# A change to a kernel

A Trainium2 kernel in Tile. Each change is traced through the code before it is run; then its result is given, and at the end why.

## The inputs

From the reference program:

~~~python
D_MODEL = 1024
BATCH = 1
SEQ = 512
DEPTH = 2
D_MIX = D_MODEL
HG_HEADS = 4
HG_DK = 128
HG_DV = 128
HG_W = HG_HEADS * HG_DV
HG_CHUNK = 64
NSA_HEADS = 8
NSA_KV_HEADS = 2
NSA_DH = 64
NSA_G = NSA_HEADS // NSA_KV_HEADS
NSA_W = NSA_HEADS * NSA_DH
KV_W = NSA_KV_HEADS * NSA_DH
CMP_BLOCK = 32
CMP_STRIDE = 16
CMP_HIDDEN = 128
SLC_BLOCK = 64
SLC_TOPK = 16
SLC_Q_BLOCK = 64
WINDOW = 512
Q_BLOCK = 128
FORCE_SCORE = 1e4
ROPE_THETA = 500000.0
ROPE_DIM = NSA_DH // 4
PLE_DIM = 256
RMS_EPS = 1e-6
IN_SPLITS = (HG_W,) * 5 + (NSA_W,) + (KV_W,) * 6 + (3 * NSA_HEADS, NSA_W)
IN_COLS = 5 * HG_W + NSA_W + 6 * KV_W + 3 * NSA_HEADS + NSA_W
MEM_LEN = 256
CONV_WIDTH = 256
CONV_K = 3
RET_HEADS = 4
RET_QK_DIM = 64
RET_V_DIM = 128
RET_CHUNK = 128
RET_QK = RET_HEADS * RET_QK_DIM
RET_V = RET_HEADS * RET_V_DIM
ROPE_BASE = 10000.0
SG_GROUPS = 4
SG_GROUP_DIM = 64
SG_WIDTH = SG_GROUPS * SG_GROUP_DIM
SG_CHUNK = 128
N_BRANCH = 3
XA_HEADS = 4
XA_HEAD_DIM = D_MODEL // XA_HEADS
def setup_inputs(seed=0):
    out = dict(first_inputs(seed))
    for name, value in second_inputs(seed + 1).items():
        if name != "x":
            out[name + "_2"] = value
    return out
def setup_inputs(seed=0):
    import zlib
    import numpy as np
    out = dict(_drawn_inputs(seed))
    spreads = {}
    factors = {'hgrn_onorm_g': 3.812,
     'nsa_qnorm_g': 8.0,
     'nsa_knorm_g': 8.0,
     'cmp_pe': 4.693,
     'ple_norm_g': 4.327,
     'ret_gn_2': 7.25,
     'sg_ln_2': 8.0,
     'norm_xa_2': 8.0,
     'norm_mem_2': 8.0,
     'norm_ffn_2': 2.951,
     'final_norm_2': 2.854}
    for name, (base, spread) in spreads.items():
        noise = np.random.default_rng([zlib.crc32(name.encode()), seed]).standard_normal(out[name].shape)
        drawn = base * np.exp(spread * noise) if base else spread * noise
        out[name] = __import__('jax').numpy.asarray(drawn.astype(out[name].dtype))
    for name, factor in factors.items():
        out[name] = (out[name] * factor).astype(out[name].dtype)
    return out
~~~

## The kernel

This version passes the check below. Parts that the changes do not touch are left out, as marked.

~~~python
import numpy as np
from contextlib import ExitStack
import concourse.bass as bass
import concourse.tile as tile
from concourse import mybir
from concourse._compat import with_exitstack
FT = mybir.dt.float32
FR = mybir.dt.float32r
BF = mybir.dt.bfloat16
U8 = mybir.dt.uint8
AF = mybir.ActivationFunctionType
OP = mybir.AluOpType
AX = mybir.AxisListType.X
L = 2
T = 512
D = 1024
KT = 8
TT = 4
M = 256
EPS = 1e-6
FGROUPS = (8, 7, 7)
FOFF = (0, 8, 15)
HF, HI, HQ = 512, 1024, 0
HGO, HZ = 1536, 2048
NQ = 2560
KCM, VCM, KSL, VSL, KWN, VWN = 3072, 3200, 3328, 3456, 3584, 3712
NG, NZ = 3840, 3864
PAIR = np.concatenate([np.r_[j * 64:(j + 1) * 64, (j + 4) * 64:(j + 5) * 64] for j in range(4)])
GCOL = np.array([b * 8 + hd * 4 + j for j in range(4) for b in range(3) for hd in range(2)])
RDIM = np.concatenate([np.r_[0:16, 32:48], np.r_[16:32, 48:64]])
RPERM = np.concatenate([h * 64 + RDIM for h in range(4)])
# ... lines 32 to 70 left out
def fm(w):
    k, n = w.shape
    return w.reshape(k // 128, 128, n).transpose(1, 0, 2).reshape(128, -1)
def w_arrays(a):
    w1, w2 = a["w_in"], a["w_in_2"]
    def cols(l, c, n=128):
        return w1[l][:, c:c + n]
# ... lines 78 to 107 left out
        def c2(nm, n, perm=None):
            w = w2[l][:, W2_IN[nm]:W2_IN[nm] + n]
            return w if perm is None else w[:, perm]
# ... lines 111 to 140 left out
LATE = 2
LEVELS = (64, 32, 16, 8, 4, 2, 1)
def consts():
# ... lines 144 to 172 left out
    c["ncos"], c["nsin"] = np.tile(cos, (2, 1)), np.tile(sin, (2, 1))
    inv = (f32(10000.0) ** (-np.arange(32, dtype=f32) / f32(32))).astype(f32)
    ang = (pos[:, None] * inv[None, :]).astype(f32)
    rc, rs = np.cos(ang).T, np.sin(ang).T
# ... lines 177 to 180 left out
    c["rcos"], c["rsin"] = np.tile(cos, (2, 1)), np.tile(sin, (2, 1))
# ... lines 182 to 190 left out
CORDER = ("ident", "causal", "cmask", "lm", "lt", "lmask", "blk2", "ncos", "nsin",
          "rcos", "rsin", "decay", "zeta", "xi", "cd", "tril")
CWIDTH = dict(ident=128, causal=128, cmask=256, lm=768, lt=256, lmask=448, blk2=2,
              ncos=512, nsin=512, rcos=512, rsin=512, decay=512, zeta=4, xi=256, cd=2, tril=128)
COFF = {}
# ... lines 196 to 199 left out
CTOTAL = _o
PORDER = (("norm_g", 8), ("ple", 8), ("nmix", 8), ("nxa", 8), ("nmem", 8), ("nffn", 8), ("onorm", 1), ("qg", 1),
          ("kg", 3), ("pe", 64), ("cw2", 128), ("conv", 6), ("rgn", 4))
POFF = {}
# ... lines 204 to 208 left out
PTOTAL = _o + 8
def params(a):
    def colw(v):
        return v.reshape(-1, 128).T
    def two(v):
        return np.concatenate([v, v])[:, None]
    out = []
    for nm, _ in PORDER:
        for l in range(L):
# ... lines 218 to 227 left out
            elif nm == "pe":
                out.append(np.concatenate([np.tile(a["cmp_pe"][l, s].T, (2, 1)) for s in range(2)], axis=1))
# ... lines 230 to 237 left out
def tiles_t(x):
    return np.ascontiguousarray(x.T.reshape(-1, 128, x.shape[0]).transpose(1, 0, 2))
# ... lines 240 to 263 left out
HALVES = (slice(0, 64), slice(64, 128))
class Norm:
    def __init__(self, k, n=T, wait=1, rows=False):
        self.k, self.n, self.acc, self.done = k, n, k.nacc, 0
        if rows:
            k.lent = [0, 0] + [1] * rows
            self.done = 1
            self.rc_ = None
        if wait is not None:
            k.mid = [lambda: None] * wait + [lambda: self.to(1), lambda: self.to(2)]
    def to(self, step):
        if self.done < 1 <= step:
            self.rc_ = self.k.norm_cols(self.acc, self.n)
            self.done = 1
        if self.done < 2 <= step:
            self.rs_ = self.k.norm_rows(self.rc_, self.n) if self.rc_ is not None else self.k.norm_all(self.acc)
            self.done = 2
    def get(self, i):
        self.to(i)
        return self.rs_ if i == 2 else self.rc_[:, :, 0]
    rs = property(lambda self: self.get(2))
    rc = property(lambda self: self.get(1))
class Kern:
    def __init__(self, ctx, tc, w, x, p, mem, prm, cst, sgw, rows, out):
        self.tc, self.nc = tc, tc.nc
        self.w, self.x, self.p, self.mem, self.prm_d, self.cst_d, self.sgw_d, self.rows_d, self.out = w, x, p, mem, prm, cst, sgw, rows, out
        pool = lambda name, **k: ctx.enter_context(tc.tile_pool(name=name, **k))
        self.cp = self.bp = pool("cst", bufs=1)
        self.wp = pool("wts", bufs=1)
        self.ap = pool("act", bufs=1)
        self.sp = pool("small", bufs=1)
        self.ps = pool("psum", bufs=1, space=bass.MemoryType.PSUM)
# ... lines 296 to 299 left out
        self.split_i = 0
        self.raw, self.hl = {}, {}
        self.n = 0
    def slot(self, name="a", dt=FT):
        return self.ap.tile([128, 512], dt, name=name, tag="a", bufs=self.NSLOT)
    def yslot(self, name="y", dt=FR):
        return self.ap.tile([128, 512], dt, name=name, tag="a", bufs=self.NSLOT)
    def small(self, shape, name="sm", dt=FT, bufs=8):
        return self.sp.tile(shape, dt, name=name, tag=f"{name}", bufs=bufs)
    LIN, XB = 2, 6
    lent = []
    def lin_bank(self):
        if self.lent and self.lent.pop(0):
            return self.xbank("lin_" + self.lname)
        return self.ps.tile([128, 512], FT, name="lin_" + self.lname, tag="lin", bufs=self.LIN)
    def tm_bank(self):
        if self.LIN >= 4:
            return self.lin_bank()
        return self.ps.tile([128, 512], FT, name="lin_" + self.lname, tag="xb", bufs=self.XB)
    def xbank(self, name="xb"):
        return self.ps.tile([128, 512], FT, name=name, tag="xb", bufs=self.XB)
    NSLOT = 41
    RAW, HLB = 4, 2
    def load_ahead(self, upto, parts=1):
        while self.dma_i < min(len(self.plan), upto):
            i = self.dma_i
            key, n = self.plan[i]
            t = self.wp.tile([128, 1024], FT, name="wraw", tag="wraw", bufs=self.RAW)
            src = self.w[int(self.woff[i]):int(self.woff[i]) + 128 * n].rearrange("(p n) -> p n", p=128)
            self.raw[i] = t
            self.dma_i += 1
            m = n // parts
            for o in range(0, n, m):
                self.nc.sync.dma_start(t[:, o:o + m], src[:, o:o + m])
                yield
    def load_to(self, upto):
        for _ in self.load_ahead(upto):
            pass
    def ahead(self):
        with self.tc.high_priority(offset=None if self.wi else 0):
            self._ahead()
    def _ahead(self):
        self.load_to(self.wi + self.RAW + 1)
        while self.split_i < min(self.dma_i, self.wi + self.HLB):
# ... lines 344 to 349 left out
            h = self.wp.tile([128, 1024], FR, name="whi", tag="whi", bufs=self.HLB)
            lo = self.wp.tile([128, 1024], FR, name="wlo", tag="wlo", bufs=self.HLB)
            m = n if i else n // 2
            for o in range(0, n, m):
                c = slice(o, o + m)
                self.nc.scalar.activation(h[:, c], t[:, c], AF.Copy)
                eng = self.nc.gpsimd if key[0] in ("nz","hgo","hz") else self.nc.vector
                eng.tensor_tensor(lo[:, c], t[:, c], h[:, c].bitcast(FT), op=OP.subtract)
            self.hl[i] = (h, lo)
    def chunk(self, key, shape):
        self.ahead()
        i = self.wi
        assert self.plan[i][0] == key, (self.plan[i], key)
        self.wi += 1
        self.lname = f"{key[0]}{key[1]}"
        n = self.plan[i][1]
        f = lambda t: t[:, :n].rearrange("p (k c) -> p k c", c=shape)
        if key[0] == "cw1":
            return f(self.raw.pop(i))
        h, lo = self.hl.pop(i)
        return f(h), f(lo)
    fill = iter(())
    def pump(self, n=1):
        for _ in range(n):
            next(self.fill, None)
    mid = []
    def tick(self):
        if self.mid:
            self.mid.pop(0)()
    def acc_fm(self, ps, wh, wl, xs, n=T, first=True, last=True):
        mm = self.nc.tensor.matmul
        for k, (xh, xl) in enumerate(xs):
            a, b = first and k == 0, last and k == len(xs) - 1
            mm(ps[:, :n], lhsT=wh[:, k, :], rhs=xh[:, :n], start=a, stop=False)
            mm(ps[:, :n], lhsT=wh[:, k, :], rhs=xl[:, :n], start=False, stop=False)
            mm(ps[:, :n], lhsT=wl[:, k, :], rhs=xh[:, :n], start=False, stop=b)
    def lin_steps(self, key, xs, n=T):
        wh, wl = self.chunk(key, 128)
        ps = self.lin_bank()
        h = len(xs) // 2
        self.acc_fm(ps, wh[:, :h], wl[:, :h], xs[:h], n, last=False)
        self.tick()
        yield
        self.acc_fm(ps, wh[:, h:], wl[:, h:], xs[h:], n, first=False)
        self.tick()
        return ps
    def lin_fm(self, key, xs, n=T):
        steps = self.lin_steps(key, xs, n)
        try:
            while True:
                next(steps)
        except StopIteration as e:
            return e.value
    def lin_tm(self, keys, ncol, xs, ntt=TT):
        mm = self.nc.tensor.matmul
# ... lines 405 to 419 left out
        return pss
    def split(self, src, name="y", scale=None):
        h, lo = self.yslot(name + "h"), self.yslot(name + "l")
        self.nc.scalar.activation(h, src, AF.Copy)
        self.nc.vector.tensor_tensor(lo, src, h.bitcast(FT), op=OP.subtract)
        return h, lo
    def stacked(self, src, name):
        xs = [self.yslot(name) for _ in range(2)]
        for x, (a, b) in zip(xs, (HALVES, HALVES[::-1])):
            self.nc.scalar.activation(x[a], src[a], AF.Copy)
            self.nc.vector.tensor_tensor(x[b], src[a], x[a].bitcast(FT), op=OP.subtract)
        return xs
    def norm_begin(self, g, warm=6):
        self.warm_at = warm
        self.ng, self.nacc, self.xs = g, None, []
    def norm_sq(self, k):
        self.sumsq(self.h[k], k == 0, 512, k >= 5)
        if k == self.warm_at:
            self.warm(self.nacc)
    def warm(self, after):
        self.nc.scalar.activation(self.small([128, 1], "warm", bufs=2), after[:, :1], AF.Sqrt, scale=0.0, bias=self.eps)
    def norm_tile(self, k, m=512):
        nc = self.nc
        h, g = self.h[k], self.ng[:, k:k + 1]
        xh = self.ap.tile([128, 512], FR, name="xh", tag="xh", bufs=8)
        xl = self.ap.tile([128, 512], FR, name="xl", tag="xl", bufs=8)
        for o in range(0, 512, m):
            c = slice(o, o + m)
            nc.scalar.activation(xh[:, c], h[:, c], AF.Copy, scale=g)
            nc.vector.scalar_tensor_tensor(xl[:, c], h[:, c], g, xh[:, c].bitcast(FT), op0=OP.mult, op1=OP.subtract)
        self.xs.append((xh, xl))
    def norm_full(self, k, N):
        t = self.slot("xn")
        self.nc.vector.scalar_tensor_tensor(t, self.h[k], self.ng[:, k:k + 1], N.rs, op0=OP.mult, op1=OP.mult)
        xh = self.ap.tile([128, 512], FR, name="xh", tag="xh", bufs=8)
        xl = self.ap.tile([128, 512], FR, name="xl", tag="xl", bufs=8)
        self.nc.scalar.activation(xh, t, AF.Copy)
        self.nc.vector.tensor_tensor(xl, t, xh.bitcast(FT), op=OP.subtract)
        return xh, xl
    def sumsq(self, h, first, n, late=False):
        nc = self.nc
        sq = self.slot("sq")
        nc.scalar.activation(sq[:, :n], h[:, :n], AF.Square)
        if first:
            self.nacc = sq
        else:
            acc = self.slot("nacc")
            eng = nc.vector if late else nc.gpsimd
            eng.tensor_tensor(acc[:, :n], self.nacc[:, :n], sq[:, :n], op=OP.add)
            self.nacc = acc
    def rsqrt(self, out, ps, scale):
        nc = self.nc
        nc.scalar.activation(out, ps, AF.Sqrt, scale=scale, bias=self.eps[:out.shape[0]])
        nc.vector.reciprocal(out, out)
    def norm_cols(self, acc, n):
        nt = n // 128
        ps = self.xbank("nps")
        for t in range(nt):
            self.nc.tensor.matmul(ps[:, 2 * t:2 * t + 2], lhsT=acc[:, t * 128:(t + 1) * 128], rhs=self.ones[:, :2],
                                  start=True, stop=True)
        rc = self.small([128, 4, 2], "rc", bufs=3)
        self.rsqrt(rc[:, :nt], ps[:, :2 * nt].rearrange("p (t u) -> p t u", u=2), 1.0 / D)
        return rc
    def norm_all(self, acc):
        ps = self.xbank("nps")
        self.total(ps, self.split(acc, "nacc"))
        rs = self.ap.tile([128, 512], FT, name="rs", tag="rs", bufs=2)
        self.rsqrt(rs, ps, 1.0 / D)
        return rs
    def total(self, ps, sq, ones=None):
        for i, x in enumerate(sq):
            self.nc.tensor.matmul(ps, lhsT=ones or self.ones_r, rhs=x, start=i == 0, stop=i == 1)
    def norm_rows(self, rc, n):
        ps = self.spread([rc[:, t, 0:1] for t in range(n // 128)])
        rs = self.ap.tile([128, 512], FT, name="rs", tag="rs", bufs=2)
        self.nc.scalar.activation(rs[:, :n], ps[:, :n], AF.Copy)
        return rs
    def evac(self, ps, rs, name="e"):
        t = self.slot(name)
        self.nc.vector.tensor_tensor(t, ps, rs, op=OP.mult)
        return t
    def start(self):
        nc = self.nc
        self.ones = self.cp.tile([128, 128], FT, name="ones")
# ... lines 504 to 509 left out
        g0 = self.cp.tile([128, KT], FT, name="g0")
        self.prm = self.cp.tile([128, PTOTAL], FT, name="prm")
        ahead = self.load_ahead(4, 2)
        nc.sync.dma_start(g0, self.prm_d[:, POFF["norm_g"][0]:POFF["norm_g"][0] + KT])
        for k in range(KT):
            h = self.cp.tile([128, 512], FT, name=f"h{k}")
# ... lines 516 to 528 left out
        self.ones_r = self.cp.tile([128, 128], FR, name="ones_r")
        nc.vector.tensor_copy(self.ones_r, self.ones)
        self.eps = self.cp.tile([128, 1], FT, name="eps")
        nc.vector.memset(self.eps, EPS)
        self.c = {}
        def load(nm, dt=FT, eng=None):
            n = CWIDTH[nm]
            src = self.cst_d[:, COFF[nm]:COFF[nm] + n]
            if dt == FT:
                t = self.bp.tile([128, n], FT, name="c_" + nm)
                nc.sync.dma_start(t, src)
            else:
                t = self.bp.tile([128, n], dt, name="c_" + nm)
# ... lines 542 to 550 left out
        self.identb = self.cp.tile([128, 128], BF, name="identb")
        nc.vector.tensor_copy(self.identb, self.ident)
        self.qg = self.cp.tile([128, L], FT, name="qg8")
        nc.vector.tensor_scalar(self.qg, self.P("qg"), 0.125, None, op0=OP.mult)
        self.og = self.cp.tile([128, L], FT, name="og4")
        nc.vector.tensor_scalar(self.og, self.P("onorm"), 0.25, None, op0=OP.mult)
        self.rg = self.cp.tile([128, L * 4], FT, name="rg2")
        nc.vector.tensor_scalar(self.rg, self.P("rgn"), 0.5, None, op0=OP.mult)
    def P(self, nm, l=None):
        o, c = POFF[nm]
        if l is None:
            return self.prm[:, o:o + c * L]
        return self.prm[:, o + l * c:o + (l + 1) * c]
    def first_consts(self, pool):
        self.bp = pool
        for nm, dt in (("lm", FR), ("lt", FR), ("lmask", U8), ("causal", BF), ("cmask", BF)):
            self.load(nm, dt)
        for nm in ("blk2", "ncos", "nsin"):
            self.load(nm)
    def second_consts(self, pool):
        self.bp = pool
        for nm in ("rcos", "rsin", "decay", "zeta", "xi", "cd", "tril"):
            self.load(nm)
    def first(self, l):
        nc = self.nc
        N = Norm(self)
# ... lines 577 to 583 left out
        def begin():
            wh, wl = self.chunk(("wout", l, 0), 128)
            ps = self.lin_bank()
            self.gy.append(self.split(gate[3], "y"))
            ys = self.gy + self.yn
            self.acc_fm(ps, wh[:, :7], wl[:, :7], ys, last=False)
            part.extend((ps, wh, wl, ys))
# ... lines 591 to 606 left out
        N = Norm(self, rows=2)
        xs = self.xs
        self.norm_begin(self.P("norm_g", 1) if l == 0 else self.P("nmix", 0), None)
        def pg(m, ps):
            z = self.evac(ps, N.rs, "pg")
            nc.scalar.activation(z, z, AF.Tanh, scale=0.5)
            if m == 7:
                self.warm(z)
            nc.vector.scalar_tensor_tensor(z, z, 1.0, pp[m], op0=OP.add, op1=OP.mult)
            nc.vector.tensor_tensor(self.h[m], self.h[m], z, op=OP.add)
            self.norm_sq(m)
        ps = [self.lin_fm(("wpg", l, m), xs) for m in range(2)]
        for m in range(8):
            pg(m, ps[m] if m < 2 else self.lin_fm(("wpg", l, m), xs))
        for m in range(8):
            self.norm_tile(m)
    def first_fill(self, l, xs, gate):
        nc = self.nc
        lin = self.lin_steps
        ks, sqs = [], []
        st = self.small([128, 6, 4, 2], "qkst", bufs=1)
        self.rq = st
        self.kh = self.ap.tile([128, 2, 2, 512], FR, name="kh", tag="kh", bufs=1)
        self.kl = self.ap.tile([128, 2, 512], FR, name="kl", tag="kl", bufs=1)
        def norm_in(i):
            ps = self.xbank("qst")
            self.stat_cols(ps, sqs[i], 0, self.c["blk2"])
            nc.vector.tensor_copy(st[:, i], ps[:, :8].rearrange("p (t h) -> p t h", h=2))
        def norm_all():
            f = st.rearrange("p i t h -> p (i t h)")
            self.rsqrt(f, f, 1.0 / 64)
        def norm_out(i):
            e = self.slot("half")
            nc.vector.tensor_copy(e.rearrange("p (t h d) -> p t h d", h=2, d=64),
                                  st[:, 4 + i, :, :, None].to_broadcast([128, 4, 2, 64]))
            ps = self.spread([e[:, t * 128:(t + 1) * 128] for t in range(TT)])
            k = ks[i]
            nc.vector.tensor_tensor(k, k, ps, op=OP.mult)
            for hd, (a, b) in enumerate((HALVES, HALVES[::-1])):
                nc.scalar.activation(self.kh[a, hd, i], k[a], AF.Copy)
                nc.scalar.activation(self.kh[b, hd, i], k[a], AF.Copy)
                nc.vector.tensor_tensor(self.kl[a, i], k[a], self.kh[a, hd, i].bitcast(FT), op=OP.subtract)
        def gate_in(nm, i):
            ps = yield from lin((nm, l, i), xs)
            t = self.slot("th")
            nc.scalar.activation(t, ps, AF.Tanh, scale=0.5)
            if nm == "hgo":
                nc.gpsimd.tensor_scalar(t, t, 1.0, None, op0=OP.add)
                es.append(t)
                return
            nc.vector.scalar_tensor_tensor(t, t, 1.0, ps, op0=OP.add, op1=OP.mult)
            if nm == "nz":
                self.nzg.append(t)
                return
            nc.gpsimd.tensor_tensor(t, t, es[i], op=OP.mult)
            for c in range(4):
                s = slice(c * 128, (c + 1) * 128)
                nc.gpsimd.tensor_tensor(t[:, s], t[:, s], self.O[c][:, i * 128:(i + 1) * 128], op=OP.mult)
            gate.append(t)
            if i == 1:
                px.extend(self.split(s, "p") for s in pin)
            if i:
                self.gy.append(self.split(gate[i - 1], "y"))
        self.q0, self.q1, self.nzg, self.pp = [], [], [], []
        es, px, pin, rs = [], [], [], []
        def rotated(i):
            if i < 4:
                self.q1.append(self.stacked(rs[i], "q1"))
            else:
                ks.append(rs[i])
        for i in range(6):
            ps = yield from lin(("nq", l, i) if i < 4 else (("ksl", "kwn")[i - 4], l), xs)
            sq = self.slot("qsq")
            nc.scalar.activation(sq, ps, AF.Square)
            sqs.append(sq)
            q = self.slot("q")
            g = self.qg[:, l:l + 1] if i < 4 else self.P("kg", l)[:, i - 3:i - 2]
            nc.scalar.activation(q, ps, AF.Copy, scale=g)
            rs.append(self.rope(q))
            if i < 4:
# ... lines 687 to 691 left out
        small = [lambda: (norm_in(5), rotated(5)), norm_all]
        small += [lambda i=i: norm_out(i) for i in range(2)]
        def cmp(t):
            if t < TT:
                self.nsa_cmp(t, 0)
            if t:
                self.nsa_cmp(t - 1, 1)
# ... lines 699 to 719 left out
    def ple(self, l, px, i):
        wh, wl = self.chunk(("wpp", l, i), 128)
        for m in range(4):
            ps = self.lin_bank()
            self.acc_fm(ps, wh[:, m * 2:m * 2 + 2], wl[:, m * 2:m * 2 + 2], px)
            t = self.slot("pp")
            self.nc.scalar.activation(t, ps, AF.Copy, scale=0.5)
            self.pp.append(t)
            if m % 2:
                yield m
    def hgrn_in(self, l, xs, N):
# ... lines 731 to 735 left out
        for t in range(TT):
            fl = self.slot("fl")
            nc.scalar.activation(fl, pf[t], AF.Copy, scale=N.rc[:, t:t + 1])
            self.kt.append(fl)
        cm = [self.evac(self.lin_fm((nm, l), xs), N.rs, "cm") for nm in ("kcm", "vcm")]
# ... lines 741 to 746 left out
        for t in range(TT):
            v = self.slot("V")
            nc.scalar.activation(v, pv[t], AF.Copy, scale=N.rc[:, t:t + 1])
            self.V.append(v)
        pv = self.lin_tm([("vtm", l, i) for i in range(3)], 280, xs)
# ... lines 752 to 761 left out
        self.hq = []
        for h, todo in enumerate(((0,), (0, 1), (0, 1), ())):
            ps = self.lin_fm(("hq", l, h), xs)
            self.hq.append(self.slot("hq"))
# ... lines 766 to 769 left out
    def forget(self, l):
# ... lines 771 to 783 left out
        for t in range(TT):
            lsig, fl = ln1[t], fls[t]
            nc.vector.scalar_tensor_tensor(lsig, fl, 0.0, lsig, op0=OP.min, op1=OP.subtract)
            nc.vector.tensor_tensor(fl, lsig, fl, op=OP.subtract)
            with self.tc.issue_after(last.ins):
                e = nc.scalar.activation(fl, fl, AF.Exp)
# ... lines 790 to 816 left out
    def hgrn_mix(self, l):
        nc = self.nc
        mm = nc.tensor.matmul
# ... lines 820 to 825 left out
        def chunk_split(c):
            lfs[c] = self.stacked(self.lf[c], "lf")
        def chunk_in(c):
            lf = lfs.pop(c)
            kt = self.kt[c]
            kq = self.ap.tile([128, 4, 320], FT, name="kq", tag="kq", bufs=2)
# ... lines 832 to 873 left out
        def scores(c, h, Es):
# ... lines 875 to 878 left out
            for i, hs in enumerate(LEVELS[:-1]):
                E = Es[i // 4][:, i % 4 * 128:i % 4 * 128 + 128]
# ... lines 881 to 894 left out
        def chunk_out(c, S):
            lf, kq, kd, ebl, A, qb = cs.pop(c)
            V = self.V[c]
# ... lines 898 to 921 left out
        E = {0: levels(0, 0)}
        S = None
        for i, (c, h) in enumerate(units):
# ... lines 925 to 930 left out
            if h == 0 and c:
                S = chunk_out(c - 1, S)
# ... lines 933 to 936 left out
    DEEP = 2
    APUMP = tuple(map(int, "001111111010011101101111"))
    HPUMP = (1,) * 16
    def stat_cols(self, ps, sq, o, rhs):
        n = rhs.shape[1]
        for t in range(TT):
            self.nc.tensor.matmul(ps[:, (o + t) * n:(o + t + 1) * n], lhsT=sq[:, t * 128:(t + 1) * 128], rhs=rhs,
                                  start=True, stop=True)
    def squares(self, ps, st, name):
        o, sq = self.slot(name), self.slot("sq")
        self.nc.scalar.activation(o, ps, AF.Copy)
        for i in range(4):
            s = slice(i * 128, (i + 1) * 128)
            self.nc.scalar.activation(sq[:, s], o[:, s], AF.Square, accum_out=st[:, i:i + 1])
        return o
    def scaled(self, o, r, eng):
        o3 = o.rearrange("p (i e) -> p i e", i=4)
        eng.tensor_tensor(o3, o3, r[:, :, None].to_broadcast([128, 4, 128]), op=OP.mult)
        return o
    def turned(self, o):
        ps = self.xbank("spr")
        for i in range(4):
            s = slice(i * 128, (i + 1) * 128)
            self.nc.tensor.transpose(ps[:, s], o[:, s], self.ident)
        return ps
    def stat_inv(self, ps, n, scale, name):
        r = self.small([128, 16], name, bufs=2)
        self.rsqrt(r[:, :n], ps[:, :n], scale)
        return r
    def spread(self, cols):
        ps = self.xbank("spr")
        for t, c in enumerate(cols):
            c = c if c.shape[1] == 128 else c.to_broadcast([128, 128])
            self.nc.tensor.transpose(ps[:, t * 128:(t + 1) * 128], c, self.ident)
        return ps
    def hgrn_out(self, l, c):
        if c == 0:
            assert len(self.O) == 4
            self.rsqrt(self.ost, self.ost, 1.0 / 128)
            for i in range(4):
                self.scaled(self.O[i], self.ost[:, i * 4:i * 4 + 4], self.nc.gpsimd)
        ps = self.turned(self.O[c])
        self.nc.scalar.activation(self.O[c], ps, AF.Copy, scale=self.og[:, l:l + 1])
    ROT = [(i + 8) % 16 if i < 16 else i for i in range(32)]
    ROT2 = [(i + 16) % 32 for i in range(32)]
    def rope(self, q, tab="n", rot=None):
        nc = self.nc
        sh = self.slot("sh")
        nc.vector.stream_shuffle(sh, q, rot or self.ROT)
        o = self.slot("rp")
        nc.gpsimd.tensor_tensor(o, q, self.c[tab + "cos"], op=OP.mult)
        nc.gpsimd.tensor_tensor(sh, sh, self.c[tab + "sin"], op=OP.mult)
        nc.gpsimd.tensor_tensor(o, o, sh, op=OP.add)
        return o
    def compress(self, l, s, cm):
        nc = self.nc
        mm = nc.tensor.matmul
        pe = self.P("pe", l)[:, s * 32:(s + 1) * 32]
        kk = []
        for x in range(2):
# ... lines 997 to 1000 left out
            for kv in range(2):
                src = cm[kv * 64:kv * 64 + 64].rearrange("p (b i u) -> p b i u", i=8, u=2)
                for par in range(2):
                    pr = slice(par * 64, par * 64 + 64)
                    b = pe[kv * 64:kv * 64 + 64, x * 16:x * 16 + 16].rearrange("p (i u) -> p i u", u=2)[:, None, :, par]
                    nc.vector.tensor_tensor(t3[pr, kv, :32 - x], src[:, x:, :, par], b.to_broadcast([64, 32 - x, 8]), op=OP.add)
            kk.append(t)
        yield
        ps = self.xbank("pc")
        for x in range(2):
            w = self.chunk(("cw1", l, s * 2 + x), 128)
# ... lines 1012 to 1015 left out
        with self.tc.high_priority(offset=300):
            nc.scalar.activation(th, ps[:, :64], AF.Tanh, scale=0.5)
            nc.vector.scalar_tensor_tensor(hT[:, 0], th, 1.0, ps[:, :64], op0=OP.add, op1=OP.mult)
            nc.vector.tensor_copy(hT[:, 1], hT[:, 0])
        yield
        p2 = self.xbank("pc2")
        mm(p2[:, :64], lhsT=hT.rearrange("p a c -> p (a c)"), rhs=self.P("cw2", l)[:, s * 64:(s + 1) * 64], start=True, stop=True)
        if s:
            vc = self.small([128, 128], "vc", bufs=1)
            self.vc = [self.small([128, 128], "vc" + x, dt=FR, bufs=1) for x in "hl"]
            nc.gpsimd.memset(vc, 0.0)
            for i in range(4):
                r = slice(i * 32, i * 32 + 32)
                nc.scalar.activation(vc[r, (i % 2) * 64:(i % 2) * 64 + 64], p2[r, :64], AF.Copy, scale=0.5)
            nc.gpsimd.tensor_copy(self.vc[0], vc)
            nc.gpsimd.tensor_tensor(self.vc[1], vc, self.vc[0].bitcast(FT), op=OP.subtract)
            return
        kc = self.small([64, 2, 64], "kc", bufs=1)
        sq = self.small([64, 64], "kcsq", bufs=1)
        r = self.small([64, 2], "kcr", bufs=1)
        with self.tc.high_priority(offset=300):
            nc.scalar.activation(kc[:, 0], p2[:64, :64], AF.Copy, scale=0.5)
            nc.scalar.activation(sq, kc[:, 0], AF.Square, accum_out=r[:, 0:1])
            nc.scalar.activation(r[:, 1:2], r[:, 0:1], AF.Sqrt, scale=1.0 / 64, bias=self.eps[:64])
            nc.vector.reciprocal(r[:, 1:2], r[:, 1:2])
# ... lines 1041 to 1050 left out
    def nsa_cmp(self, t, step):
        nc = self.nc
        mm = nc.tensor.matmul
        ts = slice(t * 128, (t + 1) * 128)
        if step:
            P = self.Pc.pop(0)
# ... lines 1057 to 1059 left out
            for jj in range(2):
                nc.vector.tensor_copy(self.pc[jj][:, ts], pt[:, jj * 128:jj * 128 + 128])
            return
        if t == 0:
            self.pc = [self.slot("pcT") for _ in range(2)]
            self.Pc = []
        S = self.xbank("Sc")
        mm(S[:, :256].rearrange("p (j c) -> p j c", j=4), lhsT=self.identb,
           rhs=self.c["cmask"][:, None, t * 64:t * 64 + 64].to_broadcast([128, 4, 64]), start=True, stop=False)
        for j in range(4):
            mm(S[:, j * 64:j * 64 + 64], lhsT=self.q0[j][:, ts], rhs=self.kc, start=False, stop=j == 3)
        nm, sm = self.small([128, 8], "cnm", bufs=2), self.small([128, 8], "csm", bufs=2)
        P = self.slot("Pc")
        self.Pc.append(P)
        P3 = P[:, :256].rearrange("p (h c) -> p h c", c=32)
        f = lambda t: t[:, :256].rearrange("p (j h c) -> p j h c", h=2, c=32)
        nc.vector.tensor_tensor(f(P), f(S), self.rq[:, :4, t, :, None].to_broadcast([128, 4, 2, 32]), op=OP.mult)
        nc.vector.tensor_reduce(nm, P3, axis=AX, op=OP.max)
        nc.vector.tensor_scalar(nm, nm, -1e20, None, op0=OP.max)
        nc.vector.tensor_tensor(P3, P3, nm[:, :, None].to_broadcast([128, 8, 32]), op=OP.subtract)
        nc.scalar.activation(P[:, :256], P[:, :256], AF.Exp)
        nc.vector.tensor_reduce(sm, P3, axis=AX, op=OP.add)
# ... lines 1082 to 1085 left out
        nc.vector.scalar_tensor_tensor(s3, g, 1.0, s3, op0=OP.add, op1=OP.mult)
        nc.vector.tensor_tensor(P3, P3, sm[:, :, None].to_broadcast([128, 8, 32]), op=OP.mult)
    def cmp_split(self):
        nc = self.nc
        pcs, self.pc = self.pc, [self.yslot("pcs") for _ in range(4)]
        for j, x in enumerate(self.pc):
            a, b = HALVES[::1 - j % 2 * 2]
            nc.gpsimd.tensor_copy(x[a], pcs[j // 2][a])
            nc.gpsimd.tensor_tensor(x[b], pcs[j // 2][a], x[a].bitcast(FT), op=OP.subtract)
    def nsa_pairs(self, l, begin):
        nc = self.nc
        mm = nc.tensor.matmul
        po = [None]
        def probs(j, t, bs):
            ts = slice(t * 128, (t + 1) * 128)
            n = 128 * (t + 1)
            nb = len(bs)
            nm, sm = self.small([128, 2, 2], "nm", bufs=4), self.small([128, 2, 2], "sm", bufs=4)
            Ss = [self.xbank("S") for _ in range(2)]
            bb = slice(bs[0], bs[-1] + 1)
            for hd in range(2):
                hs, x = HALVES[hd], self.q1[j][hd]
                o = Ss[hd][:, :nb * n].rearrange("p (b s) -> p b s", b=nb)
                mm(o, lhsT=x[:, ts], rhs=self.kh[:, hd, bb, :n], start=True, stop=False)
                mm(o, lhsT=x[hs, ts], rhs=self.kl[hs, bb, :n], start=False, stop=False)
            for hd in range(2):
                o = Ss[hd][:, :nb * n].rearrange("p (b s) -> p b s", b=nb)[:, :, n - 128:]
                mm(o, lhsT=self.identb, rhs=self.c["causal"][:, None, :].to_broadcast([128, nb, 128]), start=False, stop=True)
            Ps = {}
            rq = self.rq[:, j, t]
            for hd in range(2):
                nc.vector.tensor_reduce(nm[:, :nb, hd], Ss[hd][:, :nb * n].rearrange("p (u s) -> p u s", u=nb),
                                        axis=AX, op=OP.max, negate=True)
            nc.vector.tensor_tensor(nm[:, :nb], nm[:, :nb], rq[:, None, :].to_broadcast([128, nb, 2]), op=OP.mult)
            for hd in range(2):
                P = self.slot("P")
                for i, b in enumerate(bs):
                    c = slice(i * n, i * n + n)
                    nc.scalar.activation(P[:, c], Ss[hd][:, c], AF.Exp, scale=rq[:, hd:hd + 1], bias=nm[:, i, hd:hd + 1],
                                         accum_out=sm[:, i, hd:hd + 1])
                    Ps[b, hd] = P[:, c]
            s = sm[:, :nb]
            nc.vector.tensor_scalar(s, s, 1e-30, 4.0, op0=OP.max, op1=OP.mult)
            nc.vector.reciprocal(s, s)
            o = j * 6 + 2 + bs[0] * 2
            g = self.gth[:, t, o:o + nb * 2].rearrange("p (b h) -> p b h", h=2)
            nc.vector.scalar_tensor_tensor(s, g, 1.0, s, op0=OP.add, op1=OP.mult)
            for i, b in enumerate(bs):
                nc.vector.tensor_scalar(Ps[b, 0], Ps[b, 0], sm[:, i, 0:1], None, op0=OP.mult)
                nc.scalar.activation(Ps[b, 1], Ps[b, 1], AF.Copy, scale=sm[:, i, 1:2])
            return Ps
        def values(j, t, bs, Ps):
            ts = slice(t * 128, (t + 1) * 128)
            n = 128 * (t + 1)
            if t == TT - 1 and bs[0] == 0:
                po[0] = self.xbank("no")
            PTs = []
            for hd in range(2):
                pt = self.xbank("pt")
                for k, b in enumerate(bs):
                    for i in range(t + 1):
                        s = slice(i * 128, (i + 1) * 128)
                        nc.tensor.transpose(pt[:, k * n + i * 128:k * n + (i + 1) * 128], Ps[b, hd][:, s], self.ident)
                PT = self.slot("PT")
                m = len(bs) * n
                if hd:
                    nc.scalar.activation(PT[:, :m], pt[:, :m], AF.Copy)
                else:
                    nc.vector.tensor_copy(PT[:, :m], pt[:, :m])
                PTs.append(PT)
            last = t == 0
            for k, b in enumerate(bs):
                for i in range(t + 1):
                    for hd in range(2):
                        v = self.vt[i][:, b * 128 + hd * 64:b * 128 + hd * 64 + 64]
                        mm(po[0][hd * 64:hd * 64 + 64, ts], lhsT=v, rhs=PTs[hd][:, k * n + i * 128:k * n + (i + 1) * 128],
                           start=t == TT - 1 and b == 0 and i == 0, stop=False)
            if last:
                r, (vh, vl) = HALVES[j % 2], self.vc
                mm(po[0], lhsT=vh, rhs=self.pc[j], start=False, stop=False)
                mm(po[0], lhsT=vl[r, :], rhs=self.pc[j][r, :], start=False, stop=True)
                O = self.slot("on")
                nc.vector.tensor_tensor(O, po[0], self.nzg[j], op=OP.mult)
                self.yn.append(self.split(O, "y"))
        branches = [((0, 1),), ((0, 1),), ((0,), (1,)), ((0,), (1,))]
        units = [(j, t, bs) for j in range(4) for t in reversed(range(TT)) for bs in branches[t]]
        n = len(units)
        Ps = {}
        for i in range(n + self.DEEP):
            if i < n:
# ... lines 1176 to 1182 left out
    def second(self, l):
        nc = self.nc
        N = Norm(self)
# ... lines 1186 to 1188 left out
        for t in range(TT):
            v = self.slot("rv")
            nc.scalar.activation(v, pv[t], AF.Copy, scale=N.rc[:, t:t + 1])
            mu = self.small([128, 4], "rmu", bufs=2)
            v4 = v.rearrange("p (h e) -> p h e", h=4)
            nc.vector.tensor_reduce(mu, v4, axis=AX, op=OP.add)
            nc.vector.scalar_tensor_tensor(v4, mu[:, :, None].to_broadcast([128, 4, 128]), -1.0 / 128, v4,
                                           op0=OP.mult, op1=OP.add)
            rv.append(v)
# ... lines 1198 to 1210 left out
        def cin(nm, i):
            cv[nm, i] = self.evac(self.lin_fm((nm, l, i), xs), N.rs, nm)
            if nm == "ab":
                ya.append(self.conv(l, i, cv))
        def gin(i):
            g = self.evac(self.lin_fm(("g", l, i), xs), N.rs, "g")
            th = self.slot("thg")
            nc.scalar.activation(th, g, AF.Tanh, scale=0.5)
            nc.vector.scalar_tensor_tensor(g, th, 1.0, g, op0=OP.add, op1=OP.mult)
            gs.append(g)
# ... lines 1221 to 1226 left out
        for i in range(4):
            ps = self.turned(self.rr[i])
            nc.vector.scalar_tensor_tensor(gs[i], ps, self.rg[:, l * 4 + i:l * 4 + i + 1], gs[i], op0=OP.mult, op1=OP.mult)
            yb.append(self.split(gs[i], "yb"))
        memp = self.mem_prep(l)
        next(memp)
        ms = []
        for m in range(8):
# ... lines 1235 to 1242 left out
            o = 0
            for i, y in enumerate((ya, yb, yc)):
                ps = self.lin_bank()
                self.acc_fm(ps, wh[:, o:o + len(y)], wl[:, o:o + len(y)], y)
# ... lines 1247 to 1249 left out
            nc.gpsimd.tensor_tensor(gs[0], gs[0], gs[2], op=OP.add)
            ms.append(self.split(gs[0], "mg"))
        xk = self.mem_keys(l, *mem)
        self.norm_begin(self.P("nxa", l))
# ... lines 1254 to 1259 left out
        def begin(m, o):
            wh, wl = self.chunk(("xo", l, m), 128)
            ps = self.lin_bank()
            self.acc_fm(ps, wh[:, :6], wl[:, :6], o[:6], last=False)
            part[m] = (ps, wh, wl)
        N = Norm(self)
        xv = self.mem_values(l, *mem)
        os = self.cross(l, N, xk, xv, begin)
        self.norm_begin(self.P("nffn", l))
        for m in range(8):
            if m in part:
                ps, wh, wl = part[m]
                self.acc_fm(ps, wh[:, 6:], wl[:, 6:], os[6:], first=False)
            else:
                ps = self.lin_fm(("xo", l, m), os)
            nc.vector.tensor_tensor(self.h[m], ps, self.h[m], op=OP.add)
            self.norm_tile(m)
            self.norm_sq(m)
        N = Norm(self, rows=2)
        xs = self.xs
        for gi, nf in enumerate(FGROUPS):
            ys = []
            for f in range(nf):
# ... lines 1283 to 1300 left out
    def conv(self, l, i, cv):
        nc = self.nc
        cw = self.P("conv", l)
        z, y, ab = cv["ax", i], cv["ac", i], cv["ab", i]
        nc.gpsimd.tensor_tensor(z, z, y, op=OP.mult)
        nc.vector.tensor_scalar(y, z, cw[:, 4 + i:5 + i], None, op0=OP.mult)
        nc.vector.scalar_tensor_tensor(y[:, 1:], z[:, :511], cw[:, 2 + i:3 + i], y[:, 1:], op0=OP.mult, op1=OP.add)
        nc.vector.scalar_tensor_tensor(y[:, 2:], z[:, :510], cw[:, i:1 + i], y[:, 2:], op0=OP.mult, op1=OP.add)
        nc.gpsimd.tensor_tensor(y, y, ab, op=OP.mult)
        return self.split(y, "ya")
# ... lines 1311 to 1344 left out
    def retention(self, l, q, k, v):
        nc = self.nc
        mm = nc.tensor.matmul
# ... lines 1348 to 1356 left out
        def state(j):
# ... lines 1358 to 1365 left out
            R = self.slot("R")
# ... lines 1367 to 1377 left out
        def scores(h):
            j, g = divmod(h, 2)
            gs = slice(g * 64, g * 64 + 64)
            psc = self.xbank("rsc")
            for n in range(4):
                s = slice(n * 128, (n + 1) * 128)
                mm(psc[:, s], lhsT=k[j][gs, s], rhs=q[j][gs, s], start=True, stop=True)
            sc = self.slot("rsc")
            dec = self.c["decay"][:, h * 128:(h + 1) * 128]
            nc.vector.tensor_tensor(sc.rearrange("p (n c) -> p n c", n=4), psc.rearrange("p (n c) -> p n c", n=4),
                                    dec[:, None, :].to_broadcast([128, 4, 128]), op=OP.mult)
            return sc
        def values(h, sc):
            j, g = divmod(h, 2)
            gs = slice(g * 64, g * 64 + 64)
            po = self.xbank("ro")
            for n in range(1, 4):
                s = slice(n * 128, (n + 1) * 128)
                mm(po[:, s], lhsT=qxs[j][gs, s], rhs=Rs[j][gs, (n - 1) * 128:n * 128], start=n == 1, stop=False)
            for n in range(4):
                s = slice(n * 128, (n + 1) * 128)
                mm(po[:, s], lhsT=sc[:, s], rhs=v[n][:, h * 128:(h + 1) * 128], start=False, stop=n == 3)
            rd.append(self.squares(po, st[:, h * 4:h * 4 + 4], "ro"))
# ... lines 1401 to 1412 left out
    def mem_prep(self, l):
        nc = self.nc
        g = self.P("nmem", l)
        ms, ts = [], []
        def load(k):
            t = self.slot("mem")
            nc.gpsimd.dma_start(t.rearrange("p (k m) -> p k m", k=2), self.mem[:, 2 * k:2 * k + 2, :])
            ts.append(t)
# ... lines 1421 to 1444 left out
        N = Norm(self, M, None)
# ... lines 1446 to 1467 left out
    def mem_values(self, l, ms, N):
        nc = self.nc
        xv = [[None] * 2 for _ in range(2)]
        for hf in range(2):
            pv = self.lin_tm([("xv", l, hf * 4 + i) for i in range(4)], 512, ms, ntt=2)
            for t in range(2):
                vh, vl = self.yslot("xvh"), self.yslot("xvl")
                nc.scalar.activation(vh, pv[t], AF.Copy, scale=N.rc[:, t:t + 1])
                nc.vector.scalar_tensor_tensor(vl, pv[t], N.rc[:, t:t + 1], vh.bitcast(FT), op0=OP.mult, op1=OP.subtract)
                xv[t][hf] = vh, vl
        return xv
    def cross(self, l, N, xk, xv, emit_out):
        nc = self.nc
        mm = nc.tensor.matmul
        xs = self.xs
        out, qs, PTs = [], {}, {}
        def q_in(i, ps=None):
            ps = ps or self.lin_fm(("xq", l, i), xs)
            q = self.slot("xq")
            nc.vector.scalar_tensor_tensor(q, ps, 1.0 / 16, N.rs, op0=OP.mult, op1=OP.mult)
            qs[i] = self.split(q, "xq")
        def probs(h, tp):
            S = self.xbank("xS")
# ... lines 1491 to 1501 left out
            P = self.slot("xP")
# ... lines 1503 to 1523 left out
        def values(h, d):
            PT = PTs[h]
# ... lines 1526 to 1540 left out
        P = {}
# ... lines 1542 to 1570 left out
        def norm(c, acc):
            st = self.xbank("nps")
            for j, x in enumerate((acc, sqs[-1])):
                for t in range(2):
                    o = c.start + t * 128
                    nc.tensor.matmul(st[:, 2 * t:2 * t + 2], lhsT=x[:, o:o + 128], rhs=self.ones[:, :2],
                                     start=j == 0 and t == 0, stop=j == 1 and t == 1)
            rc = self.small([128, 2, 2], "rcf", bufs=2)
            self.rsqrt(rc, st[:, :4].rearrange("p (t u) -> p t u", u=2), 1.0 / D)
            return self.spread([rc[:, t, 0:1] for t in range(2)])
        def give(c, rs, m):
            y = self.slot("y").rearrange("p (i t) -> p i t", i=2)
            for i in range(2):
                nc.vector.scalar_tensor_tensor(y[:, i], self.h[m + i][:, c], g[:, m + i:m + i + 1], rs[:, :256], op0=OP.mult, op1=OP.mult)
            nc.sync.dma_start(self.out[m:m + 2, :, c].rearrange("m p t -> p m t"), y)
# ... lines 1586 to 1607 left out
def tile_kernel(ctx: ExitStack, tc: tile.TileContext, w, x, p, mem, prm, cst, sgw, rows, out):
    k = Kern(ctx, tc, w, x, p, mem, prm, cst, sgw, rows, out)
    k.start()
    with tc.tile_pool(name="c1", bufs=1) as pool:
        k.first_consts(pool)
        for l in range(L):
            k.first(l)
    with tc.tile_pool(name="c2", bufs=1) as pool:
        k.second_consts(pool)
        for l in range(L):
            k.second(l)
_INS = ["in_w", "in_x", "in_p", "in_mem", "in_prm", "in_cst", "in_sgw", "in_rows"]
def kernel(**inputs):
    import concourse.bacc as _bacc
    from concourse.bass_utils import run_bass_kernel_spmd as _run
    arrays = pack(inputs)
    nc = _bacc.Bacc("TRN2", target_bir_lowering=False, num_devices=1)
    args = [nc.dram_tensor(n, arrays[n].shape, mybir.dt.from_np(arrays[n].dtype), kind="ExternalInput").ap() for n in _INS]
    args.append(nc.dram_tensor("out_0", (KT, 128, T), FT, kind="ExternalOutput").ap())
    with tile.TileContext(nc) as tc:
        tile_kernel(tc, *args)
    r = _run(nc, [arrays], core_ids=[0])
    y = np.asarray(r.results[0]["out_0"]).reshape(D, T)
    return np.ascontiguousarray(y.T)[None]
~~~

## The check

Each version is built for the chip and then run in the instruction-level simulator with its race detector on. The run must end, and the outputs must be finite and agree with the reference within bounds. A version can fail by a data race, a semaphore race, a deadlock, NaN or inf, wrong values, a read of memory that it has not written, or a refusal by the build. The simulator fills memory that was never written with NaN and refuses most reads of bytes that still belong to an earlier tile. Tile gives a tile its slot at its first write; tiles of one tag take their slots in the order in which the code first writes them, while other ready work may be reordered; a deadlock over slots is found when the kernel is built.

## Change 1, to the kernel above

~~~diff
--- before.py
+++ after.py
@@ -318,7 +318,7 @@
         return self.ps.tile([128, 512], FT, name="lin_" + self.lname, tag="xb", bufs=self.XB)
     def xbank(self, name="xb"):
         return self.ps.tile([128, 512], FT, name=name, tag="xb", bufs=self.XB)
-    NSLOT = 41
+    NSLOT = 43
     RAW, HLB = 4, 2
     def load_ahead(self, upto, parts=1):
         while self.dma_i < min(len(self.plan), upto):
@@ -626,8 +626,7 @@
         ks, sqs = [], []
         st = self.small([128, 6, 4, 2], "qkst", bufs=1)
         self.rq = st
-        self.kh = self.ap.tile([128, 2, 2, 512], FR, name="kh", tag="kh", bufs=1)
-        self.kl = self.ap.tile([128, 2, 512], FR, name="kl", tag="kl", bufs=1)
+        self.kh, self.kl = [self.ap.tile([128, 2, 512], FR, name="k" + x, tag="k" + x, bufs=1) for x in "hl"]
         def norm_in(i):
             ps = self.xbank("qst")
             self.stat_cols(ps, sqs[i], 0, self.c["blk2"])
@@ -642,10 +641,8 @@
             ps = self.spread([e[:, t * 128:(t + 1) * 128] for t in range(TT)])
             k = ks[i]
             nc.vector.tensor_tensor(k, k, ps, op=OP.mult)
-            for hd, (a, b) in enumerate((HALVES, HALVES[::-1])):
-                nc.scalar.activation(self.kh[a, hd, i], k[a], AF.Copy)
-                nc.scalar.activation(self.kh[b, hd, i], k[a], AF.Copy)
-                nc.vector.tensor_tensor(self.kl[a, i], k[a], self.kh[a, hd, i].bitcast(FT), op=OP.subtract)
+            nc.scalar.activation(self.kh[:, i], k, AF.Copy)
+            nc.vector.tensor_tensor(self.kl[:, i], k, self.kh[:, i].bitcast(FT), op=OP.subtract)
         def gate_in(nm, i):
             ps = yield from lin((nm, l, i), xs)
             t = self.slot("th")
@@ -671,7 +668,7 @@
         es, px, pin, rs = [], [], [], []
         def rotated(i):
             if i < 4:
-                self.q1.append(self.stacked(rs[i], "q1"))
+                self.q1.append(self.split(rs[i], "q1"))
             else:
                 ks.append(rs[i])
         for i in range(6):
@@ -1022,13 +1019,16 @@
         mm(p2[:, :64], lhsT=hT.rearrange("p a c -> p (a c)"), rhs=self.P("cw2", l)[:, s * 64:(s + 1) * 64], start=True, stop=True)
         if s:
             vc = self.small([128, 128], "vc", bufs=1)
-            self.vc = [self.small([128, 128], "vc" + x, dt=FR, bufs=1) for x in "hl"]
+            self.vc = [self.small([128, 128], "vc" + x, dt=FR, bufs=1) for x in "hab"]
             nc.gpsimd.memset(vc, 0.0)
+            for x, r in zip(self.vc[1:], HALVES[::-1]):
+                nc.gpsimd.memset(x[r].bitcast(FT), 0.0)
             for i in range(4):
                 r = slice(i * 32, i * 32 + 32)
                 nc.scalar.activation(vc[r, (i % 2) * 64:(i % 2) * 64 + 64], p2[r, :64], AF.Copy, scale=0.5)
             nc.gpsimd.tensor_copy(self.vc[0], vc)
-            nc.gpsimd.tensor_tensor(self.vc[1], vc, self.vc[0].bitcast(FT), op=OP.subtract)
+            for x, r in zip(self.vc[1:], HALVES):
+                nc.gpsimd.tensor_tensor(x[r], vc[r], self.vc[0][r].bitcast(FT), op=OP.subtract)
             return
         kc = self.small([64, 2, 64], "kc", bufs=1)
         sq = self.small([64, 64], "kcsq", bufs=1)
@@ -1103,14 +1103,15 @@
             nm, sm = self.small([128, 2, 2], "nm", bufs=4), self.small([128, 2, 2], "sm", bufs=4)
             Ss = [self.xbank("S") for _ in range(2)]
             bb = slice(bs[0], bs[-1] + 1)
-            for hd in range(2):
-                hs, x = HALVES[hd], self.q1[j][hd]
-                o = Ss[hd][:, :nb * n].rearrange("p (b s) -> p b s", b=nb)
-                mm(o, lhsT=x[:, ts], rhs=self.kh[:, hd, bb, :n], start=True, stop=False)
-                mm(o, lhsT=x[hs, ts], rhs=self.kl[hs, bb, :n], start=False, stop=False)
-            for hd in range(2):
-                o = Ss[hd][:, :nb * n].rearrange("p (b s) -> p b s", b=nb)[:, :, n - 128:]
-                mm(o, lhsT=self.identb, rhs=self.c["causal"][:, None, :].to_broadcast([128, nb, 128]), start=False, stop=True)
+            os = [S[:, :nb * n].rearrange("p (b s) -> p b s", b=nb) for S in Ss]
+            qh, ql = self.q1[j]
+            for i, (x, k) in enumerate(((qh, self.kh), (ql, self.kh), (qh, self.kl))):
+                for o, hs in zip(os, HALVES):
+                    mm(o, lhsT=x[hs, ts], rhs=k[hs, bb, :n], start=i == 0, stop=False)
+            for i in range(2):
+                for o, hs in zip(os, HALVES[::1 - 2 * i]):
+                    mm(o[:, :, n - 128:], lhsT=self.identb[hs], rhs=self.c["causal"][hs, None, :].to_broadcast([64, nb, 128]),
+                       start=False, stop=i == 1)
             Ps = {}
             rq = self.rq[:, j, t]
             for hd in range(2):
@@ -1161,9 +1162,8 @@
                         mm(po[0][hd * 64:hd * 64 + 64, ts], lhsT=v, rhs=PTs[hd][:, k * n + i * 128:k * n + (i + 1) * 128],
                            start=t == TT - 1 and b == 0 and i == 0, stop=False)
             if last:
-                r, (vh, vl) = HALVES[j % 2], self.vc
-                mm(po[0], lhsT=vh, rhs=self.pc[j], start=False, stop=False)
-                mm(po[0], lhsT=vl[r, :], rhs=self.pc[j][r, :], start=False, stop=True)
+                mm(po[0], lhsT=self.vc[0], rhs=self.pc[j], start=False, stop=False)
+                mm(po[0], lhsT=self.vc[1 + j % 2], rhs=self.pc[j], start=False, stop=True)
                 O = self.slot("on")
                 nc.vector.tensor_tensor(O, po[0], self.nzg[j], op=OP.mult)
                 self.yn.append(self.split(O, "y"))
~~~

### Trace

1. The diff, hunk by hunk.
- `NSLOT` 41 to 43: tag "a" in SBUF gains two [128, 512] fp32 slots.
- `kh` shrinks from [128, 2, 2, 512] to [128, 2, 512]; `kl` keeps its shape; tags "kh", "kl", bufs=1.
- `norm_out`: one ScalarE copy into `kh[:, i]`, one VectorE subtract into `kl[:, i]`, all 128 partitions.
- `rotated`: `q1[i]` becomes (hi, lo) from `split`; still two "a" slots.
- `compress`: `self.vc` becomes three FR tiles, tags "vch", "vca", "vcb"; two new GpSimd memsets through `.bitcast(FT)`; two half subtracts.
- `probs`: score matmuls become K=64, three per bank; the causal mask becomes two K=64 matmuls per bank, one per row half.
- `values`: the last matmul becomes K=128 with `self.vc[1 + j % 2]`.

2. Space per partition. Two slots add 2 × 2048 = 4096 bytes. `kh` falls from 8192 to 4096 bytes, freeing 4096. "vcl" (512 bytes) is replaced by "vca" and "vcb" (1024 bytes). Net growth is 512 bytes. The total cannot be formed, since allocations in `start` and elsewhere are left out. PSUM keeps LIN + XB = 2 + 6 = 8 banks.

3. Slot deadlock? `split` takes two `yslot` tiles, as `stacked` did. The xb requests in `probs` and `values` are unchanged. More "a" slots only loosen the ring. No new slot wait arises.

4. Is `kh`/`kl` written before it is read? `norm_out(i)` runs for i = 0, 1 from `small += [lambda i=i: norm_out(i) for i in range(2)]`, writing `kh[:, i]` and `kl[:, i]` in full. `probs` reads `k[hs, bb, :n]` with bb inside 0:2 and n ≤ 512. Input and output start at partition 0 for both VectorE inputs. Every byte read has a writer.

5. Score values. Before: x = stacked tile with hi of head hd on half a and lo on half b, times kh duplicated on both halves, giving qh·kh + ql·kh; then qh·kl on half hs. After: i=0 qh·kh, i=1 ql·kh, i=2 qh·kl, each on partitions hs of head hd. The three terms are the same. Shapes: t=3, bs=(0,): n=512, nb=1, output 512 columns. t=1, bs=(0,1): n=256, 512 columns. t=0: 256 columns. All fit one bank. `start=i == 0` fires once on each bank, and lhsT has 128 columns, so all four quadrants are cleared.

6. Mask values. `identb[hs]` is [64, 128]; identb[hs].T @ causal[hs] gives causal rows hs on output partitions hs and zero elsewhere. At i=0 `HALVES[::1]`: bank 0 gets rows 0:64, bank 1 rows 64:128. At i=1 `HALVES[::-1]`: bank 0 gets rows 64:128, bank 1 rows 0:64. Each bank ends with the full mask added where the bits were set by the i=0 score matmul. The arithmetic matches the old single K=128 matmul.

7. Row tiles per bank. The Trainium skill, page "TensorE: Matmul & The Clock Gate", says the row tile position follows the operands' start partition and that matmuls on distinct row groups run concurrently, starting a few ns apart. Issue sequence for one `probs` call, with A = `Ss[0]`, B = `Ss[1]`, r0 = rows 0:64, r1 = rows 64:128:
- 1 A r0 start, 2 B r1 start, 3 A r0, 4 B r1, 5 A r0, 6 B r1 (scores)
- 7 A r0, 8 B r1 (mask, i=0)
- 9 A r1, 10 B r0 (mask, i=1)
Through matmul 8 each bank sees a single row tile. Matmul 9 writes bank A from row tile r1, onto columns n−128:n of each block and all 128 partitions, the same bytes that matmul 7 writes from row tile r0. Matmul 10 does the same to bank B against matmul 8, with only matmul 9 between.

8. Does anything order 7 before 9, or 8 before 10? All four are TensorE instructions into the same PSUM tile, and Tile gives two TensorE instructions queue order only. The Trainium skill, page "PSUM — Partial Sum Buffer", says different row tiles may not access one bank at the same time, that software must synchronise them, and that two such writes into one bank × quadrant raise a collision. Matmuls start and complete in program order, which leaves their durations free to overlap. Matmul 8 shares the row group of 9 and may hold 9 back in time, but it writes another bank and is no semaphore on 7. No printed line waits between them. The old code never mixed two 64-row tiles in a bank: K=128, then K=64 on one half, then K=128. The first unit is (j=0, t=3, bs=(0,)) of layer 0, and it already contains this pair on columns 384:512. This is a PSUM bank conflict unordered on every schedule, unless the builder inserts a wait of its own.

9. `vc` tiles. `zip(self.vc[1:], HALVES[::-1])`: vca rows 64:128 and vcb rows 0:64 are zeroed. `zip(self.vc[1:], HALVES)`: vca rows 0:64 and vcb rows 64:128 get the lo part. Both tiles are fully written. The subtracts read `vc[r]` and `vc[0][r]` at equal start partitions, in SBUF, legal for GpSimd. Neighbours on GpSimd are `memset(vc)` and `tensor_copy(self.vc[0], vc)`; the read-after-write on `vc[0]` is a tile dependency that Tile guards, and the memsets touch halves disjoint from the subtracts.

10. Is a memset through an fp32 view legal for a tile later read as an FR matmul operand? It is the first printed write into an FR tile through `.bitcast(FT)`; elsewhere the bitcast is on reads only. Zero has the same bits in both types. The Trainium skill does not say whether the build objects. This stays a possible refusal, not a shown one.

11. `values`, last unit t=0. `cmp_split` puts hi on half a and lo on half b, with a = rows 0:64 for even j and 64:128 for odd j; both halves of `pc[j]` are written. j=0: `vc[1]` = vca holds lo on 0:64 against pc hi, and zero against pc lo. j=1: `vc[2]` = vcb holds lo on 64:128, again against hi. j=2, 3 repeat. This equals the old `vl[r].T @ pc[j][r]`. Output is [128, 512], K=128, one bank, no start flag, as before.

12. Weighing. Steps 3 to 6, 9 and 11 close: coverage and values are preserved. A refusal for 512 extra bytes or for the bitcast memset would come first in time, but neither follows from the printed lines. The fault that the printed lines show is step 8: matmuls from row tiles 0:64 and 64:128 write the same bank with only queue order between them, in the first `probs` call. The forecast is a data race reported as a PSUM bank conflict; a pass would need the interleaved matmul or the builder to count as ordering.

Verdict before the run: it fails with a data race (chance of passing: 36 in 100).

### Result

The version failed with a data race.

~~~text
PsumBankConflict: PSUM bank conflict (core 0): PE WRITE(S_2285) and the earlier PE WRITE(S_2285) both use PSUM bank 4, partitions 0-31, and nothing orders them: the earlier instruction is PE instruction #988 and engine PE is only synchronized with PE instructions through #944. PSUM collision: two Tensor Engine matmuls from different row tiles (stationary operands at SBUF partitions 0 and 64, tiling mode 64x128) write the same PSUM bank quadrant (partitions 0-127 and 0-127) without ordering. The PE array runs different row tiles of one tiling mode concurrently; on trn2 this is NRT error 1004 (PSUM_COLLISION) at 4 or more fp32 columns per matmul and silently wrong sums at 1-2 columns.
Prior Instruction I-2293 :  PE Matmult out=[dt.float32@S_2285_set+384:[[512, 128], [1, 128]]] in=[dt.bfloat16@c_causal_229_set:[[128, 64], [1, 128]], dt.bfloat16@identb_203_set:[[128, 64], [1, 128]]] start_tensor_calc=False stop_tensor_calc=False tile_size=(64, 128) tile_position=(0, 0) ldweights=False 
Current Instruction I-2295 :  PE Matmult out=[dt.float32@S_2285_set+384:[[512, 128], [1, 128]]] in=[dt.bfloat16@c_causal_229_set+8192:[[128, 64], [1, 128]], dt.bfloat16@identb_203_set+8192:[[128, 64], [1, 128]]] start_tensor_calc=False stop_tensor_calc=True tile_size=(64, 128) tile_position=(64, 0) ldweights=False  update:S[PE_49]+=9
~~~

## Trying a fix

Step 8 found this fault: I-2293 is the i=0 mask matmul on `identb` rows 0:64, I-2295 the i=1 one on rows 64:128, both into `S_2285` at column 384, bank 4. A repair must give each bank's mask no second 64-row tile; one K=128 matmul does.

~~~diff
--- before.py
+++ after.py
@@ -1109,8 +1109,7 @@
                 for o, hs in zip(os, HALVES):
                     mm(o, lhsT=x[hs, ts], rhs=k[hs, bb, :n], start=i == 0, stop=False)
-            for i in range(2):
-                for o, hs in zip(os, HALVES[::1 - 2 * i]):
-                    mm(o[:, :, n - 128:], lhsT=self.identb[hs], rhs=self.c["causal"][hs, None, :].to_broadcast([64, nb, 128]),
-                       start=False, stop=i == 1)
+            for o in os:
+                mm(o[:, :, n - 128:], lhsT=self.identb, rhs=self.c["causal"][:, None, :].to_broadcast([128, nb, 128]),
+                   start=False, stop=True)
             Ps = {}
             rq = self.rq[:, j, t]
~~~

Each score bank now gets three matmuls from one 64-row tile and then one K=128 mask, the same step from K=64 to K=128 that the passing kernel took on both halves. The mask sum is unchanged, and no tile or byte is added. The remaining risk is a later fault that this one hid, such as values through the new `vc` tiles, whose halves are all written. A pass is likely. Chance of passing: 90 in 100.

The patched version passed the check.

The run confirms that one K=128 mask per bank removes the conflict, and that the `vc` hunk hid no second fault in this check; it was not run on a chip. The patch cures the fault and gives up the change's split mask, with its possible overlap of row tiles. The try's "A repair must give each bank's mask no second 64-row tile" is too strict: a wait between the two would also do.

## Why change 1 failed

The deciding rule, from the message and the Trainium skill, page "PSUM — Partial Sum Buffer", is that different row tiles of one tiling mode may not write one bank × quadrant together, and software must order them. Before the change, the 128-row mask kept a second 64-row tile out of each bank. On a chip, 128 columns is above the threshold of 4, so both sources give error 1004 when the writes overlap (not run on a chip).

The trace in hindsight. Steps 7 and 8 decided it.

Step 8 says "All four are TensorE instructions into the same PSUM tile". There are two tiles: 7 and 9 write `Ss[0]`, 8 and 10 write `Ss[1]`.

The result settles step 8's doubt: the builder inserted no wait. The 512 extra bytes (step 2) and the memset through `.bitcast(FT)` (step 10) were accepted by the build and stand in the patched version. The pair 8 and 10 is not reported; the patch removes it too. Steps 4 and 8 rested partly on left-out lines for call order; column 384 shows t=3 but not j.

To carry over. When a 128-row matmul is split into 64-row matmuls, list the operand start partition of every matmul per PSUM bank. Matmuls from two different row tiles of one tiling mode that write the same bank quadrant can run at once and collide unless something orders them.
